# A change to a kernel

A Trainium2 kernel in raw Bass. Each change is traced through the code before it is run; then its result is given, and at the end why.

## The inputs

From the reference program:

~~~python
D_MODEL = 1024
BATCH = 1
SEQ = 512
DEPTH = 1
D_POOL = D_MODEL // 2
POOL_WINDOWS = (2, 4, 8, 16)
POOL_GROUP = D_POOL // len(POOL_WINDOWS)
D_GLA_V = D_MODEL // 2
GLA_HEADS = 4
GLA_DK = (D_GLA_V // 2) // GLA_HEADS
GLA_DV = D_GLA_V // GLA_HEADS
GLA_RANK = 16
GATE_NORM = 16.0
GLA_CHUNK = 64
D_IN = D_POOL + 2 * GLA_HEADS * GLA_DK + 2 * D_GLA_V + 2 * GLA_RANK
N_EXPERTS = 32
N_GROUPS = 4
EXPERTS_PER_GROUP = N_EXPERTS // N_GROUPS
TOP_K = 2
D_FF = 512
MOE_BLOCK = 512
EPS = 1e-6
kernel_name = "hybrid_pool_gla_groupmoe_adaln_encoder"
_drawn_inputs = setup_inputs
def setup_inputs(seed: int = 0) -> dict:
    key = jax.random.key(seed)
    ks = jax.random.split(key, 20)
    f32 = jnp.float32
    nrm = lambda k, shape, scale: jax.random.normal(k, shape, f32) * scale
    L, D = DEPTH, D_MODEL
    return {
        "x": nrm(ks[0], (BATCH, SEQ, D), 1.0),
        "c": nrm(ks[1], (BATCH, D), 1.0),
        "w_mod": nrm(ks[2], (L, D, 6 * D), 0.5 * D ** -0.5),
        "b_mod": nrm(ks[3], (L, 6 * D), 0.02),
        "w_in": nrm(ks[4], (L, D, D_IN), D ** -0.5),
        "w_pool": nrm(ks[5], (L, len(POOL_WINDOWS), POOL_GROUP, POOL_GROUP), POOL_GROUP ** -0.5),
        "pool_scale": 1.0 + nrm(ks[6], (L, D_POOL), 0.02),
        "w_gk_up": nrm(ks[7], (L, 2, GLA_RANK, GLA_HEADS * GLA_DK), GLA_RANK ** -0.5),
        "b_gk": nrm(ks[8], (L, 2, GLA_HEADS * GLA_DK), 0.1),
        "gla_norm_g": 1.0 + nrm(ks[9], (L, GLA_DV), 0.02),
        "w_out": nrm(ks[10], (L, D, D), D ** -0.5),
        "w_router": nrm(ks[11], (D, N_EXPERTS), D ** -0.5),
        "b_router": nrm(ks[12], (N_EXPERTS,), 0.01),
        "w1": nrm(ks[13], (L, N_EXPERTS, D, D_FF), D ** -0.5),
        "w3": nrm(ks[14], (L, N_EXPERTS, D, D_FF), D ** -0.5),
        "w2": nrm(ks[15], (L, N_EXPERTS, D_FF, D), D_FF ** -0.5),
        "final_g": 1.0 + nrm(ks[16], (D,), 0.02),
    }
def setup_inputs(seed=0):
    import zlib
    import numpy as np
    out = dict(_drawn_inputs(seed))
    spreads = {}
    factors = {'pool_scale': 5.452, 'b_gk': 4.255, 'gla_norm_g': 4.331, 'final_g': 2.869}
    for name, (base, spread) in spreads.items():
        noise = np.random.default_rng([zlib.crc32(name.encode()), seed]).standard_normal(out[name].shape)
        drawn = base * np.exp(spread * noise) if base else spread * noise
        out[name] = __import__('jax').numpy.asarray(drawn.astype(out[name].dtype))
    for name, factor in factors.items():
        out[name] = (out[name] * factor).astype(out[name].dtype)
    return out
~~~

## The kernel

This version passes the check below. Parts that the changes do not touch are left out, as marked.

~~~python
from contextlib import ExitStack
import numpy as np
import concourse.bass as bass
from concourse import mybir
F32 = mybir.dt.float32
F32R = mybir.dt.float32r
BF16 = mybir.dt.bfloat16
I32 = mybir.dt.int32
ALU = mybir.AluOpType
ACT = mybir.ActivationFunctionType
AX_X = mybir.AxisListType.X
P = 128
D = 1024
S = 512
KD = D // P
# ... lines 16 to 23 left out
E_N, G_N, EPG = 32, 4, 8
DFF = 512
KF = DFF // P
EPS = 1e-6
CAP = 64
PAIRS = E_N // 2
ROUNDS = S // CAP
UNIT = 4096
RING = 8
SLOTS = 9
# ... lines 34 to 37 left out
XTRA = S * 2 // CAP
HALVES_FIRST = (0, 2, 4, 6, 1, 3, 5, 7)
AHEAD = 2
BUFS = 4
# ... lines 42 to 57 left out
def constants():
# ... lines 59 to 61 left out
    cp[:, 128:192] = 1 + np.arange(CAP)[None]
    cp[:, 192:200] = -CAP * np.arange(ROUNDS)[None]
# ... lines 64 to 97 left out
STREAM = dict(m0=0, m2=1, u=2, m1=3, m3=0, qk=1, m4=MIDDLE, v=3, g=0, m5=2, m6=1, m7=3, wo0=2, wo1=1, m8=3, m9=0,
              m10=3, m11=0)
SUMMED = ["m4", "m5", "m6", "m7", "m10", "m11"]
# ... lines 101 to 103 left out
SPLIT = ["u", "qk", "v", "g", "wo0", "wo1"]
# ... lines 105 to 118 left out
PRE_USES = [list(STREAM.values()).count(i) for i in range(SLOTS)]
def build(nc, A, out, g2_row, x1_row):
    ctx = ExitStack()
    with ctx:
        def sb(name, shape, dt=F32):
            return ctx.enter_context(nc.sbuf_tensor(name, shape, dt))
        def sem(name):
            return ctx.enter_context(nc.semaphore(name))
        first = (nc.sbuf_base + 63) // 64 * 64
        total = RING * UNIT + 4 * UNIT + 3 * D + 976
        def place(name, at, shape, dt=F32):
# ... lines 130 to 133 left out
            return nc.alloc_sbuf_tensor_at(name, shape, dt, offset=first + 4 * at)
        assert first + 4 * total <= nc.sbuf_usable_end
        X1, BIG, MID, LOW = (RING * UNIT + i * UNIT for i in range(4))
        YA = RING * UNIT + 4 * UNIT
# ... lines 138 to 156 left out
        y_hi = place("y_hi", YA, [P, D], F32R)
        y_raw = place("y_raw", YA + D, [P, D])
        y_lo = place("y_lo", YA + D, [P, D], F32R)
# ... lines 160 to 170 left out
        slot_tok = place("slot_tok", BIG + D, [P, BUFS, S], F32R)
# ... lines 172 to 191 left out
        w_slot = take(BUFS + 1)
        row_of = take(BUFS + 1).bitcast(I32)
# ... lines 194 to 262 left out
        hid_t = low[:, 3584:4096].rearrange("p (k s) -> p k s", k=KF)
        bank = [ctx.enter_context(nc.psum_tensor(f"bank{i}", [P, 512], F32)) for i in range(8)]
        def sems(names):
            return [sem(n) for n in names.split()]
        landed = [sem(f"landed{i}") for i in range(SLOTS)]
        x_in = [sem(f"x_in{t}") for t in range(NT)]
        cols_in, ident_in, keep_in, tmp_in, small_in, wr_in, bias_rows_in, bias_in, g2bias_in, mod_summed, consts_kept = sems(
            "cols_in ident_in keep_in tmp_in small_in wr_in bias_rows_in bias_in g2bias_in mod_summed consts_kept")
        job_done, out_scalar, out_vector = sems("job_done out_scalar out_vector")
        vector_chain, pool_chain = sems("vector_chain pool_chain")
        cs_ready, cb_ready, ssq_ready, std_ready, xn_ready = sems("cs_ready cb_ready ssq_ready std_ready xn_ready")
        h_mixed, h_parts, wr_parts, w_hi_ready, w_lo_ready, chunk_used = sems("h_mixed h_parts wr_parts w_hi_ready w_lo_ready chunk_used")
        cat_hi_ready, cat_lo_ready, h2_saved = sems("cat_hi_ready cat_lo_ready h2_saved")
        pads_zero, pooled, neg_abs, gate_exp, softplus, b_ready = sems("pads_zero pooled neg_abs gate_exp softplus b_ready")
        exp_ready, qe_ready, kd_ready, att_zero = sems("exp_ready qe_ready kd_ready att_zero")
        ss_done, ss_root, rst_ready, cat_ready, mix_scaled, h2_scaled, h2_ready, lgt_done, lgt_out, chosen = sems(
            "ss_done ss_root rst_ready cat_ready mix_scaled h2_scaled h2_ready lgt_done lgt_out chosen")
        g2_zero, rows_zero, moe_init = sems("g2_zero rows_zero moe_init")
        ident_rounded = sem("ident_rounded")
        rank_cols, p_ready, gath, turned, xg_ready, pt_psum, pt_ready, w_ready = sems(
            "rank_cols onehot_ready gathered turned xg_ready pt_psum pt_ready w_ready")
        a_done, sil_ready, hid_ready, t_done, hidt_ready = sems(
            "up_done sil_ready hid_ready hid_transposed hidt_ready")
        y_done, yf_ready, yh_ready, yl_ready, c_done, acc_done = sems(
            "down_done yf_ready yh_ready yl_ready combined acc_done")
        listed, x_weights, x_rank, x_hot, x_slots, x_cols, x_pt, x_gath, x_turn, x_xg, x_up, x_sil, x_hid = sems(
            "extra_listed extra_weights extra_rank extra_hot extra_slots extra_cols extra_slots_ready extra_gathered extra_turned extra_xg extra_up extra_silu extra_hid")
        x_t, x_ht, x_down, x_yf, x_yh, x_yl, x_c, x_added, x_end, lists_chain = sems(
# ... lines 291 to 296 stand in the diff
            return w.rearrange("(k p) n -> p k n", p=P)
        def unit(slot, k):
            if slot == MIDDLE:
                return mid.rearrange("p (k n) -> p k n", k=k)
            return ring[:, slot, :].rearrange("p (k n) -> p k n", k=k)
        def pre_source(name):
            if name[0] == "m":
                i = int(name[1:])
                return rows(w_mod)[:, :, i * 512:(i + 1) * 512]
            if name[:2] == "wo":
                i = int(name[2:])
                return rows(w_out)[:, :, i * 512:(i + 1) * 512]
            i = dict(u=0, qk=1, v=2, g=3)[name]
            return rows(w_in)[:, :, i * 512:(i + 1) * 512]
        UNITS, XUNIT = [], []
        for p_ in range(PAIRS):
            UNITS += [(p_, k_) for k_ in range(UPP)]
            if p_ == XPAIR:
                XUNIT = list(range(len(UNITS), len(UNITS) + XUNITS))
                UNITS += [(None, k_) for k_ in range(XUNITS)]
        FIRST = [UNITS.index((p_, 0)) for p_ in range(PAIRS)]
        tail_slot = UNITS.index((PAIRS - 2, 4)) % SLOTS
        assert all(n_ % SLOTS != tail_slot for n_ in range(FIRST[PAIRS - 1], len(UNITS)))
        tail_fg = ring[:, tail_slot, 0:D]
# ... lines 321 to 326 stand in the diff
        def full(eng, name):
            eng.wait_ge(job_done, JOB[name] + 1)
            return bank[JOB[name] % 8]
        def read_out(eng, name):
            if name in OUT_SCALAR:
                eng.wait_ge(out_scalar, OUT_SCALAR.index(name) + 1)
            else:
                eng.wait_ge(out_vector, OUT_VECTOR.index(name) + 1)
        def count_of_blocks(eng):
            return eng.value_load(extra_n[0:1, 0:1], min_val=0, max_val=XTRA)
        def further_rounds(eng, go_on, begin=None):
            blocks = count_of_blocks(eng)
            with eng.If(blocks > 0):
                go_on(0)
                with eng.If(blocks > 1):
                    with eng.Fori(1, XTRA) as j:
                        with eng.If(blocks > j):
                            if begin is not None:
                                begin(j)
                            go_on(j)
        def used_up(eng, name):
            if name[:2] == "wo":
                eng.wait_ge(job_done, JOB[f"{name}3"] + 1)
            elif name in SUMMED:
                eng.wait_ge(mod_summed, KD * (SUMMED.index(name) + 1))
            elif name in SPLIT:
                count = KD * (SPLIT.index(name) + 1)
                eng.wait_ge(w_hi_ready, count)
                eng.wait_ge(w_lo_ready, count)
            else:
                eng.wait_ge(job_done, JOB["mr" + name[1:]] + 1)
        @block.sync
        def _(sp):
            x_r = A["x"][0].rearrange("(t p) n -> p t n", p=P)
            sp.dma_start(cols, A["cols"]).then_inc(cols_in, 16)
            for t in range(NT):
                sp.dma_start(x1[:, t, :], x_r[:, t, :]).then_inc(x_in[t], 16)
            for name, slot in STREAM.items():
                if arrival(name) > 1:
                    used_up(sp, [n for n in NAMES if STREAM[n] == slot][arrival(name) - 2])
# ... lines 367 to 378 stand in the diff
                elif n == 6:
                    sp.wait_ge(job_done, JOB["o3"] + 1)
                    sp.wait_ge(ss_done, 1)
                elif n == 7:
                    sp.wait_ge(job_done, JOB["mb11"] + 1)
                    sp.wait_ge(consts_kept, 1)
                elif n == PRE_SLOTS:
                    sp.wait_ge(job_done, JOB["wo13"] + 1)
                elif n == MIDDLE:
                    sp.wait_ge(job_done, JOB["hT31"] + 1)
                    sp.wait_ge(h2_saved, 16 * NT)
                    sp.wait_ge(gath, 16)
                expert_unit(n)
            sp.wait_ge(moe_init, 1)
            sp.wait_ge(listed, 1)
            blocks_ahead = sp.value_load(extra_n[0:1, 1:2], min_val=AHEAD, max_val=XTRA + AHEAD)
            def slot_used_up(n):
                p, k = UNITS[n]
                if p is None:
                    sp.wait_ge(x_down if k == 2 else x_up, blocks_ahead)
                elif k < 4:
                    sp.wait_ge(a_done, 2 * p + (1 + k // 2))
                else:
                    sp.wait_ge(y_done, 2 * p + 2)
            def extra_units(j):
                e = sp.value_load(extra_e[0:1, bass.ds(j, 1)], min_val=0, max_val=E_N - 1)
                if not isinstance(j, int):
                    sp.wait_ge(x_down, j + AHEAD)
# ... lines 407 to 418 stand in the diff
            for t in range(NT):
                sp.wait_ge(fin, t + 1)
                sp.dma_start(out_r[:, t, :], acc[:, t, :]).then_inc(stored, 16)
            sp.wait_ge(stored, 16 * NT)
        def h2_tile(eng, t):
            eng.wait_ge(h2_ready, t + 1)
        def partial_bank(t):
            return bank[JOB[f"hT{t // 2}{t % 2}"] % 8]
        @block.tensor
        def _(pe):
            mm = nc.tensor.matmul
            todo = iter(JOBS)
            def start(name):
                assert next(todo) == name, name
                j = JOB[name]
                if j >= 8:
                    read_out(pe, JOBS[j - 8])
                return bank[j % 8]
            def slot_in(name, k=KD):
                slot = STREAM[name]
                pe.wait_ge(landed[slot], 16 * arrival(name))
                return unit(slot, k)
            def mod_rows(i, b=None):
                if b is None:
                    b = start(f"mr{i}")
                w = slot_in(f"m{i}")
                for k in range(KD):
                    j = k % 4
                    last = mm(b[32 * j:32 * j + 32, :], cb[:, k, :], w[:, k, :], start=k < 4, stop=k >= 4,
                              tile_position=(0, 32 * j), skip_group_check=True)
                last.then_inc(job_done, 1)
            def mod_columns(b, i):
                read_out(pe, f"mr{i}")
                for j in range(4 * i, 4 * i + 4):
                    last = mm(b[:, j:j + 1], modr[:, j * P:(j + 1) * P], quarter, start=True, stop=True)
# ... lines 454 to 484 left out
            def three(out_, hi, lo, w_h, w_l, k, stop, stationary_w):
                for n, (x_, y_) in enumerate(((hi, w_h), (hi, w_l), (lo, w_h))):
                    lhs, rhs = (y_, x_) if stationary_w else (x_, y_)
                    last = mm(out_, lhs, rhs, start=k == 0 and n == 0, stop=stop and n == 2)
# ... lines 489 to 495 left out
            def product(unit_name, names, a_hi, a_lo, stationary_w, ready=None):
                banks = []
                for k in range(KD):
# ... lines 499 to 501 left out
                    if ready is not None:
                        ready(k)
                    for i in range(4):
                        if k == 0:
                            banks.append(start(names[i]))
                        b = banks[i]
                        s_ = slice(i * P, (i + 1) * P)
# ... lines 509 to 526 left out
            for i in range(4):
                b = start(f"gk{i}")
                mm(b[:, :], wup[:, i // 2, (i % 2) * P:(i % 2 + 1) * P], r_t, start=True, stop=True).then_inc(job_done, 1)
            product("v", [f"v{i}" for i in range(4)], h_hi, h_lo, False)
            for g in range(4):
# ... lines 532 to 534 left out
                mm(b[:, :], wpool[:, g, :], up[:, o + left:o + left + S], start=True, stop=True).then_inc(job_done, 1)
            product("g", [f"g{i}" for i in range(4)], h_hi, h_lo, True)
            for d in range(2):
                for pr in range(2):
                    b = start(f"kdt{d}{pr}")
                    pe.wait_ge(kd_ready, 2 * d + pr + 1)
                    for t in range(NT):
                        c = slice(t * P, (t + 1) * P)
                        last = nc.tensor.transpose(b[:, c], kd[:, d, pr, c], ident)
                    last.then_inc(job_done, 1)
            for d in range(2):
                for pr in range(2):
                    b = [start(f"att{d}{2 * pr + hh}") for hh in range(2)]
                    pe.wait_ge(qe_ready, 2 * d + pr + 1)
                    for t in range(NT):
                        c = slice(t * P, (t + 1) * P)
                        for hh in range(2):
                            r = slice(hh * DK, (hh + 1) * DK)
                            last = mm(b[hh][:, c], ke[r, d, pr, c], qe[r, d, pr, c], start=True, stop=True)
# ... lines 554 to 556 left out
            def updates(d, pr):
                read_out(pe, f"kdt{d}{pr}")
                b = [start(f"upd{d}{pr}{par}") for par in range(2)]
                for t in range(NT):
                    for hh in range(2):
                        for par in range(2):
                            r = slice(par * CHUNK, (par + 1) * CHUNK)
                            h = 2 * pr + hh
                            last = mm(b[par][hh * DK:(hh + 1) * DK, t * P:(t + 1) * P],
# ... lines 566 to 569 left out
            def summed_rows(i):
# ... lines 571 to 573 left out
                mm(b[:, :], ones, mod_sum[n], start=True, stop=True).then_inc(job_done, 1)
            def outputs(pr):
# ... lines 576 to 578 left out
                for t in range(NT):
                    for hh in range(2):
                        h = 2 * pr + hh
                        mm(b[hh][:, t * P:(t + 1) * P], v_s[:, t, h * DV:(h + 1) * DV], att[:, h, t * P:(t + 1) * P],
# ... lines 583 to 589 left out
                    for n, (d, ch, si) in enumerate(parts):
                        c = slice(ch * CHUNK, (ch + 1) * CHUNK)
                        for hh in range(2):
                            r = slice(hh * DK, (hh + 1) * DK)
                            last = mm(b[hh][:, c], st[d][r, pr, si, :], qe[r, d, pr, c], start=False, stop=n == len(parts) - 1)
# ... lines 595 to 607 left out
            for i in (8, 9):
                b = start(f"mb{i}")
                read_out(pe, f"mr{i}")
                mm(b[:, :], sel, mrow[:, i - 8, :], start=True, stop=True).then_inc(job_done, 1)
            squares = bank[JOB["rb3"] % 8]
            def sums_of_squares():
                for h in range(HEADS):
                    read_out(pe, f"o{h}")
                    last = mm(squares[32 * h:32 * h + 32, :], ones[:, 0:32], sq[:, h, :], start=True, stop=True,
                              tile_position=(0, 32 * h), skip_group_check=True)
                last.then_inc(ss_done, 1)
            def norms_spread():
                pe.wait_ge(rst_ready, 1)
                for h in range(HEADS):
                    b = norm_banks[h]
                    r_ = slice(32 * h, 32 * h + 32)
                    mm(b[:, :], sel[r_, :], rst[r_, :], start=True, stop=True, tile_position=(32 * h, 0)).then_inc(job_done, 1)
# ... lines 625 to 635 left out
            def second_half(t):
                b = start(f"wo1{t}")
                s_ = slice(t * P, (t + 1) * P)
# ... lines 639 to 648 left out
            def router(t):
                read_out(pe, f"hT{t}1")
                for k in range(KD):
                    j = k % 4
                    last = mm(partial_bank(t)[32 * j:32 * j + 32, 0:P], wrt[:, k, :], h2t[:, k, t * P:(t + 1) * P],
                              start=k < 4, stop=k >= 4, tile_position=(0, 32 * j), skip_group_check=True)
                last.then_inc(lgt_done, 1)
            def logits(t):
                pe.wait_ge(lgt_out, max(t, 1) + 1)
                return mm(lg[:, t * E_N:(t + 1) * E_N], logits_t[:, t * P:(t + 1) * P], fold_r, start=True, stop=True)
# ... lines 659 to 682 left out
            h2_transposed(2)
            router(1)
            unread(6, wo13_bank)
            pe.wait_ge(lgt_out, 1)
            h2_transposed(3)
            router(2)
            start("lg")
            logits(0)
            logits(1)
            router(3)
            logits(2)
            logits(3).then_inc(job_done, 1)
            unread(62, wo13_bank)
            b = start("rk")
            pe.wait_ge(chosen, 1)
            for t in range(NT):
                for u in range(t + 1):
                    last = mm(b[:, t * E_N:(t + 1) * E_N], lower_b if u == t else ones_b, chosen_b[:, u, :],
                              start=u == 0, stop=u == t)
            last.then_inc(job_done, 1)
            b = start("cnt")
            for u in range(NT):
                last = mm(b[:, 0:E_N], ones_b, chosen_b[:, u, :], start=u == 0, stop=u == NT - 1)
            last.then_inc(job_done, 1)
            pe.wait_ge(out_vector, len(OUT_VECTOR))
            pe.wait_ge(out_scalar, len(OUT_SCALAR))
# ... lines 709 to 714 stand in the diff
                by_k = rows_[:, :].rearrange("s (p k) -> s k p", k=KD)
                for k in range(KD):
                    g = (G0, G1)[k // 4]
                    last = nc.tensor.transpose(g[:, (k % 4) * P:(k % 4 + 1) * P], by_k[:, k, :], ident)
                    if k % 4 == 3:
                        last.then_inc(done, 1)
            def turn_hid():
                by_k = hid.rearrange("s (p k) -> s k p", k=KF)
                for k in range(KF):
                    last = nc.tensor.transpose(TB[:, k * P:(k + 1) * P], by_k[:, k, :], ident)
                return last
            def slots_to_partitions():
                for e in range(2):
                    for t in range(NT):
                        mm(A1[e * CAP:(e + 1) * CAP, 0:5], onehot[:, t, e * CAP:(e + 1) * CAP],
                           pair_cols[:, t, e, :], start=t == 0, stop=t == NT - 1)
# ... lines 731 to 739 stand in the diff
                                  unit(n % SLOTS, KD)[:, k, :], start=k == 0, stop=k == KD - 1)
                return last
            def down_half(n0, hf):
                bk = (Y0, Y1)[hf]
                for k in range(KF):
                    for e in range(2):
                        n = n0 + 4 + e
                        last = mm(bk[e * CAP:(e + 1) * CAP, :], hid_t[:, k, e * CAP:(e + 1) * CAP],
# ... lines 748 to 753 stand in the diff
                mm(bk[:, :], slot_tok[:, buf, t * P:(t + 1) * P], hi[:, c], start=True, stop=False)
                return mm(bk[:, :], slot_tok[:, buf, t * P:(t + 1) * P], lo[:, c], start=False, stop=True)
            def extra_up_product(xb):
                for k in range(KD):
                    for at_, w in ((0, 1), (1, 0)):
                        c = slice(at_ * CAP, (at_ + 1) * CAP)
                        last = mm(A1[c, :], xb[:, k, c], unit(XUNIT[w] % SLOTS, KD)[:, k, :], start=k == 0, stop=k == KD - 1)
                return last
            def extra_down_product():
                for k in range(KF):
                    for hf in range(2):
                        last = mm(Y0[hf * CAP:(hf + 1) * CAP, :], hid_t[:, k, 0:CAP],
                                  unit(XUNIT[2] % SLOTS, KF)[:, k, hf * 512:(hf + 1) * 512],
                                  start=k == 0, stop=k == KF - 1)
                return last
            def extra_combine_group(g, bk):
                t, hf = g // 2, g % 2
                r = slice(hf * CAP, (hf + 1) * CAP)
                mm(bk[:, :], extra_slots[r, t * P:(t + 1) * P], extra_y_hi[r, :], start=True, stop=False)
                return mm(bk[:, :], extra_slots[r, t * P:(t + 1) * P], extra_y_lo[r, :], start=False, stop=True)
            def turn(q):
                pe.wait_ge(gath, 16 * q + 16)
                turn_rows(xg_rows, turned)
            pe.wait_ge(moe_init, 1)
            pe.wait_ge(ident_rounded, 1)
            unread(7, Y0)
            pe.wait_ge(p_ready, 1)
            slots_to_partitions().then_inc(pt_psum, 1)
            unread(5, Y0)
            pe.wait_ge(p_ready, 2)
            pe.wait_ge(pt_ready, 1)
            pe.wait_ge(w_ready, 1)
            slots_to_partitions().then_inc(pt_psum, 1)
            unread(42, Y0)
            turn(0)
            def extra_begin(j):
                pe.wait_ge(pt_ready, XPAIR + 2)
                pe.wait_ge(w_ready, XPAIR + 2)
                pe.wait_ge(x_hot, j + 1)
                slots_to_partitions().then_inc(x_slots, 1)
            def pair(p):
                n0 = FIRST[p]
                before = p > 0
# ... lines 797 to 802 stand in the diff
                def combine(groups):
# ... lines 804 to 810 stand in the diff
                    pe.wait_ge(x_cols, 1)
                    pe.wait_ge(x_pt, 1)
                if before:
                    pe.wait_ge(sil_ready, p)
                weights(0)
                up_product(n0, xg[:, p % 2], 0).then_inc(a_done, 1)
                if p == XPAIR + 1:
                    pe.wait_ge(x_end, pe.value_load(extra_n[0:1, 1:2], min_val=AHEAD, max_val=XTRA + AHEAD))
                if before:
                    pe.wait_ge(yl_ready, 2 * p)
                    pe.wait_ge(pt_ready, p + 1 + min(to_come, 1))
                    pe.wait_ge(hidt_ready, p)
                    combine(range(4))
                    pe.wait_ge(hid_ready, p)
                weights(1)
                up_product(n0, xg[:, p % 2], 1).then_inc(a_done, 1)
                if before:
                    combine(range(4, 8))
                    pe.wait_ge(acc_done, 8 * p - 8 + 5)
                pe.wait_ge(hid_ready, p + 1)
                turn_hid().then_inc(t_done, 1)
                if nxt > 1:
                    pe.wait_ge(p_ready, p + 3)
                    if before:
                        pe.wait_ge(acc_done, 8 * p - 8 + 6)
                    else:
                        pe.wait_ge(pt_ready, 2)
                    pe.wait_ge(sil_ready, p + 1)
                    slots_to_partitions().then_inc(pt_psum, 1)
                if nxt > 0:
                    turn(p + 1)
# ... lines 842 to 850 stand in the diff
                p = XPAIR
                xb = xg[:, p % 2]
                pe.wait_ge(xg_ready, 2 * p + 4)
                pe.wait_ge(x_gath, 16 * j + 16)
                turn_rows(xg_rows, x_turn)
                pe.wait_ge(x_cols, j + 1)
                pe.wait_ge(x_xg, 2 * j + 2)
                pe.wait_ge(x_weights, 48 * j + 48)
                extra_up_product(xb).then_inc(x_up, 1)
                pe.wait_ge(x_hid, j + 1)
                turn_hid().then_inc(x_t, 1)
                pe.wait_ge(x_ht, j + 1)
                pe.wait_ge(yl_ready, 2 * p + 2)
                extra_down_product().then_inc(x_down, 1)
                pe.wait_ge(x_yl, j + 1)
                pe.wait_ge(x_pt, j + 1)
                for i, g in enumerate(HALVES_FIRST):
                    extra_combine_group(g, BLOCK_BANKS[i]).then_inc(x_c, 1)
                pe.wait_ge(x_added, 8 * j + 2)
                if not isinstance(j, int):
                    pe.wait_ge(x_added, 8 * j + 8)
            pe.wait_ge(listed, 1)
            for p in range(PAIRS):
                pair(p)
                if p == XPAIR:
# ... lines 876 to 881 stand in the diff
                combine_group(g, (PAIRS - 1) % BUFS, y_hi, y_lo, EXTRA_BANKS[i]).then_inc(c_done, 1)
        def part_free(eng, c):
            if c >= DEPTH:
                u, k = divmod(c - DEPTH, KD)
                if k < KD - 1:
                    eng.wait_ge(chunk_used, (KD - 1) * u + k + 1)
                else:
                    eng.wait_ge(job_done, JOB[LAST_JOB[u]] + 1)
        def wo_part_free(eng, c):
            hf, k = divmod(c - 4 * KD, KD)
            if hf == 0:
                eng.wait_ge(job_done, JOB["g3"] + 1)
            elif k < KD - 1:
                eng.wait_ge(chunk_used, (KD - 1) * 4 + k + 1)
            else:
                eng.wait_ge(job_done, JOB["wo03"] + 1)
        def raw_chunk(c):
            slot = STREAM[SPLIT[c // KD]]
            return unit(slot, KD)[:, c % KD, :]
        @block.scalar
        def _(act):
            a = nc.scalar.activation
            act.dma_start(cp, A["const_keep"]).then_inc(ident_in, 16)
            act.wait_ge(cols_in, 16)
            a(cs, col["c"], ACT.Silu).then_inc(cs_ready, 1)
            for t in range(NT):
                act.wait_ge(x_in[t], 16)
# ... lines 909 to 914 left out
            def high_parts(c0, c1):
                for c in range(c0, c1):
                    name = SPLIT[c // KD]
                    if c % KD == 0 or c == c0:
                        act.wait_ge(landed[STREAM[name]], 16 * arrival(name))
# ... lines 920 to 1039 left out
            def partial_sums(t):
                act.wait_ge(lgt_done, t + 1)
                c = slice(t * P, (t + 1) * P)
# ... lines 1043 to 1066 left out
            A1, A3, TB, Y0, Y1, G0, G1, CA = bank
            slots_bank = CA[:, :].bitcast(BF16)[:, 0:S]
            def take_turned(buf, hf):
                return nc.scalar.copy(xg[:, buf, 4 * hf:4 * hf + 4, :].rearrange("p k s -> p (k s)"), (G0, G1)[hf][:, :])
# ... lines 1071 to 1084 left out
            def pair(p):
                to_come = PAIRS - 1 - p
# ... lines 1087 to 1091 left out
                nc.scalar.copy(hid_t.rearrange("p k s -> p (k s)"), TB[:, :]).then_inc(hidt_ready, 1)
                if to_come > 1:
                    take_slots(p + 2, (p + 2) % BUFS)
                if to_come > 0:
# ... lines 1096 to 1098 left out
                for hf in range(2):
                    c = slice(hf * 512, (hf + 1) * 512)
                    act.wait_ge(yf_ready, 2 * p + 1 + hf)
                    nc.scalar.copy(y_hi[:, c], y_raw[:, c]).then_inc(yh_ready, 1)
            def extra_go_on(j):
# ... lines 1104 to 1107 left out
                a(sil[0:CAP, :], A1[CAP:2 * CAP, :], ACT.Silu).then_inc(x_sil, 1)
                act.wait_ge(x_t, j + 1)
                nc.scalar.copy(hid_t.rearrange("p k s -> p (k s)"), TB[:, :]).then_inc(x_ht, 1)
# ... lines 1111 to 1113 left out
            for p in range(PAIRS):
# ... lines 1115 to 1119 left out
            for t in range(NT):
                act.wait_ge(acc_done, 8 * (PAIRS - 1) + HALVES_FIRST.index(2 * t + 1) + 1)
# ... lines 1122 to 1125 left out
        def _(dve):
# ... lines 1127 to 1143 left out
            def mod_cols(half):
                b = full(dve, f"mcol{half}")
                sh, sc = slice(4 * half, 4 * half + 4), slice(8 + 4 * half, 12 + 4 * half)
# ... lines 1147 to 1178 left out
            def mod_steps(n0, n1):
                for n in range(n0, n1):
                    i, k = divmod(n, KD)
                    slot = STREAM[SUMMED[i]]
                    if k == 0:
                        dve.wait_ge(landed[slot], 16 * arrival(SUMMED[i]))
# ... lines 1185 to 1190 left out
                    v.scalar_tensor_tensor(mod_sum[i], unit(slot, KD)[:, k, :], cs[:, k:k + 1], mod_sum[i],
# ... lines 1192 to 1229 left out
            def mod_row(i):
                b = full(dve, f"mb{i}")
                c = slice((i % 2) * 512, (i % 2 + 1) * 512)
                dst = (g1b, sh2b, sc2b, g2b)[(i - 4) // 2]
                if dst is sc2b:
# ... lines 1235 to 1296 left out
            def residual(hf, t):
                b = full(dve, f"wo{hf}{t}")
                c = slice(hf * 512, (hf + 1) * 512)
# ... lines 1300 to 1341 left out
            def first_of(onehot_out, values, target, n, iota_n, taken=None):
                link(v.tensor_tensor(onehot_out, values, target.unsqueeze(2).to_broadcast([P, NT, n]), ALU.is_equal))
                link(v.scalar_tensor_tensor(onehot_out, onehot_out, -100.0, iota_n, ALU.mult, ALU.add))
                if taken is not None:
                    link(v.scalar_tensor_tensor(onehot_out, taken, 1000.0, onehot_out, ALU.mult, ALU.add))
                link(v.tensor_reduce(rt_m, onehot_out, AX_X, ALU.min))
                link(v.tensor_tensor(onehot_out, onehot_out, rt_m.unsqueeze(2).to_broadcast([P, NT, n]), ALU.is_equal))
            link(v.tensor_reduce(rt_top, rt_gs, AX_X, ALU.max))
            first_of(rt_goh, rt_gs, rt_top, G_N, iota_g)
            goh4 = rt_goh.unsqueeze(3).to_broadcast(big4)
            link(v.tensor_tensor(gview(rt_tmp), gview(rt_sel), goh4, ALU.mult))
            link(v.tensor_reduce(rt_in, gview(rt_tmp).rearrange("p t g e -> p t e g"), AX_X, ALU.add))
            link(v.tensor_tensor(rt_srt, rt_srt, goh4, ALU.mult))
            link(v.tensor_reduce(rt_t12, rt_srt[:, :, :, 0:2].rearrange("p t g e -> p t e g"), AX_X, ALU.add))
            first_of(rt_oh1, rt_in, rt_t12[:, :, 0], EPG, iota_e)
            first_of(rt_oh2, rt_in, rt_t12[:, :, 1], EPG, iota_e, taken=rt_oh1)
            link(v.tensor_tensor(rt_oh1, rt_oh1, rt_oh2, ALU.add))
            link(v.tensor_tensor(gview(rt_a), goh4, rt_oh1.unsqueeze(2).to_broadcast(big4), ALU.mult))
            v.tensor_copy(chosen_b, rt_a).then_inc(chosen, 1)
            link(v.tensor_tensor(gwt[:, :, 0:E_N], rt_a, rt_s, ALU.mult))
            link(v.tensor_reduce(rt_m, gwt[:, :, 0:E_N], AX_X, ALU.add))
            link(v.reciprocal(rt_m, rt_m))
            weights = gwt[:, :, 0:E_N]
            link(v.tensor_tensor(weights, weights, rt_m.unsqueeze(2).to_broadcast([P, NT, E_N]), ALU.mult))
            b = full(dve, "rk")
            v.scalar_tensor_tensor(rankm[:, :, 0:E_N], b[:, 0:NT * E_N].rearrange("p (t e) -> p t e", t=NT), 1.0, rt_a,
                                   ALU.add, ALU.mult).then_inc(out_vector, 1)
            b = full(dve, "cnt")
            v.tensor_copy(held, b[:, 0:E_N]).then_inc(out_vector, 1)
            dve.wait_ge(out_vector, len(OUT_VECTOR))
            for i in range(3):
                link(v.tensor_copy(w_parts[:, :, 0:E_N, i], weights))
                if i < 2:
# ... lines 1375 to 1380 stand in the diff
            def one_hot(ranks, weights, off, cols_ready, cols_count):
                v.tensor_scalar(rank_pair, ranks, off, None, ALU.add).then_inc(cols_ready, 1)
                v.tensor_copy(pair_cols[:, :, :, 0:3], weights)
                dve.wait_ge(cols_ready, cols_count)
                return v.tensor_tensor(onehot[:, :, :].rearrange("p t (e s) -> p (t e) s", e=2),
                                       rank_pair.rearrange("p t e -> p (t e)").unsqueeze(2).to_broadcast([P, NT * 2, CAP]),
                                       iota8, ALU.is_equal)
            def one_hot_pair(q):
                e = slice(2 * q, 2 * q + 2)
                return one_hot(rankm[:, :, e], w_parts[:, :, e, :], 0.0, rank_cols, q + 1).then_inc(p_ready, 1)
            def to_columns(buf):
                v.tensor_reduce(w_slot[:, buf:buf + 1], A1[:, 0:3], AX_X, ALU.add)
                return v.tensor_scalar(row_of[:, buf:buf + 1], A1[:, 3:4], A1[:, 4:5], float(S), ALU.add, ALU.add)
            def slot_columns(q, buf):
                dve.wait_ge(pt_psum, q + 1)
                to_columns(buf).then_inc(w_ready, 1)
            def weighted(raw, buf, hf):
                c = slice(hf * 512, (hf + 1) * 512)
                return v.scalar_tensor_tensor(raw[:, c], (Y0, Y1)[hf][:, :], w_slot[:, buf:buf + 1], g2b[:, c], ALU.mult, ALU.mult)
            def low_part(lo, raw, hi, hf):
                c = slice(hf * 512, (hf + 1) * 512)
                return v.tensor_tensor(lo[:, c], raw[:, c], hi[:, c].bitcast(F32), ALU.subtract)
            def add_group(g, bk):
                t, hf = g // 2, g % 2
                c = slice(hf * 512, (hf + 1) * 512)
                return v.tensor_tensor(acc[:, t, c], acc[:, t, c], bk[:, :], ALU.add)
# ... lines 1407 to 1413 stand in the diff
            slot_columns(0, 0)
            one_hot_pair(1)
            slot_columns(1, 1)
            n_lists = [0]
            def then(ins):
                n_lists[0] += 1
                ins.then_inc(lists_chain, 1)
                dve.wait_ge(lists_chain, n_lists[0])
            rounds_off = offs[:, 1:ROUNDS].unsqueeze(1).to_broadcast([P, E_N, ROUNDS - 1])
            j_plus_1 = iota[:, 0:XTRA]
            j_by_e = j_plus_1.unsqueeze(2).to_broadcast([P, XTRA, E_N])
            then(v.scalar_tensor_tensor(over, held.unsqueeze(2).to_broadcast([P, E_N, ROUNDS - 1]), -1.0, rounds_off,
                                        ALU.mult, ALU.is_lt))
            v.memset(one32, 1.0)
            then(v.tensor_reduce(blocks, over, AX_X, ALU.add))
            then(v.tensor_tensor_scan(blocks_to, one32, blocks, 0.0, ALU.mult, ALU.add))
            then(v.tensor_tensor(before_j, blocks_to.unsqueeze(1).to_broadcast([P, XTRA, E_N]), j_by_e, ALU.is_lt))
            then(v.tensor_reduce(list_e, before_j, AX_X, ALU.add))
            v.tensor_scalar(extra_e, list_e, float(E_N - 1), None, ALU.min)
            then(v.tensor_tensor(before_j, before_j, blocks.unsqueeze(1).to_broadcast([P, XTRA, E_N]), ALU.mult))
            then(v.tensor_reduce(list_r, before_j, AX_X, ALU.add))
            then(v.tensor_tensor(list_r, j_plus_1, list_r, ALU.subtract))
            v.tensor_scalar(extra_r, list_r, float(ROUNDS - 1), None, ALU.min)
            v.tensor_copy(extra_n[:, 0:1], blocks_to[:, E_N - 1:E_N])
            v.tensor_scalar(extra_n[:, 1:2], blocks_to[:, E_N - 1:E_N], float(AHEAD), None, ALU.add).then_inc(listed, 1)
            def extra_begin(j):
                e = dve.value_load(extra_e[0:1, bass.ds(j, 1)], min_val=0, max_val=E_N - 1)
# ... lines 1441 to 1444 left out
                to_columns(BUFS).then_inc(x_cols, 1)
            def pair(p):
                to_come = PAIRS - 1 - p
                if to_come > 1:
# ... lines 1449 to 1457 left out
                if to_come > 1:
                    slot_columns(p + 2, (p + 2) % BUFS)
                if p == XPAIR - 1:
                    extra_begin(0)
                for hf in range(2):
                    dve.wait_ge(y_done, 2 * p + 1 + hf)
                    weighted(y_raw, p % BUFS, hf).then_inc(yf_ready, 1)
                    dve.wait_ge(yh_ready, 2 * p + 1 + hf)
                    low_part(y_lo, y_raw, y_hi, hf).then_inc(yl_ready, 1)
            def extra_go_on(j):
                buf = BUFS
                dve.wait_ge(x_sil, j + 1)
                v.tensor_tensor(hid[0:CAP, :], sil[0:CAP, :], A1[0:CAP, :], ALU.mult).then_inc(x_hid, 1)
                dve.wait_ge(x_down, j + (AHEAD + 1))
                for hf in range(2):
                    r_ = slice(hf * CAP, (hf + 1) * CAP)
                    ins = v.scalar_tensor_tensor(extra_y_raw[r_, :], Y0[r_, :], w_slot[r_, buf:buf + 1],
# ... lines 1475 to 1479 left out
                for i, g in enumerate(HALVES_FIRST):
                    dve.wait_ge(x_c, j * 8 + (i + 1))
                    add_group(g, BLOCK_BANKS[i]).then_inc(x_added, 1)
                dve.wait_ge(x_added, 8 * j + 8)
                dve.sem_inc(x_end, 1)
            for p in range(PAIRS):
# ... lines 1486 to 1488 left out
            for i, g in enumerate(HALVES_FIRST):
                dve.wait_ge(c_done, 8 * (PAIRS - 1) + i + 1)
                add_group(g, EXTRA_BANKS[i]).then_inc(acc_done, 1)
# ... lines 1492 to 1499 left out
        def _(pool):
# ... lines 1501 to 1547 left out
            def extra_gather(j):
                pool.wait_ge(x_cols, j + 1)
                pool.wait_ge(turned, 2 * XPAIR + 4)
                gather(xg_rows, BUFS).then_inc(x_gath, 16)
                pool.wait_ge(x_turn, 2 * j + 2)
            for q in range(PAIRS):
# ... lines 1554 to 1556 left out
                gather(xg_rows, q % BUFS).then_inc(gath, 16)
# ... lines 1558 to 1597 left out
~~~

## The check

Each version is built for the chip and then run in the instruction-level simulator with its race detector on. The run must end, and the outputs must be finite and agree with the reference within bounds. A version can fail by a data race, a semaphore race, a deadlock, NaN or inf, wrong values, a read of memory that it has not written, or a refusal by the build. The simulator fills memory that was never written with NaN and refuses most reads of bytes that still belong to an earlier tile. The race detector takes semaphore waits and drains, with what follows from them, as order. Queue order serves between TensorE's matmuls and transposes, except in the row-tile case below; on another engine it does not order a compute instruction's write after an earlier compute instruction's read, whatever the distance. It also counts as data races, when nothing orders them, two engines on one PSUM bank and 32-partition quadrant, reads included; two matmuls from different row tiles of one tiling mode into one bank and quadrant; and two Pool instructions in which different Q7 cores both read or both write the same 16 partitions, the cores being counted from each operand's start partition. A wait on an engine's compute instruction covers its earlier compute instructions. Most reads of SBUF or PSUM bytes last written under another tensor's name are refused, padding included.

## Change 1, to the kernel above

~~~diff
--- before.py
+++ after.py
@@ -291,6 +291,7 @@
             "extra_transposed extra_hidt extra_down extra_yf extra_yh extra_yl extra_combined extra_added extra_end lists_chain")
         fin_table, tail_in, fin_ssq, fin_std, fin_rec, fin, stored = sems(
             "fin_table tail_in fin_ssq fin_std fin_rec fin stored")
+        first_half = [sem(f"first_half{i}") for i in range(4)]
         block = ctx.enter_context(nc.Block())
         w_mod, w_in, w_out = A["w_mod"][0], A["w_in"][0], A["w_out"][0]
         def rows(w):
@@ -321,6 +322,7 @@
         w1_r = A["w1"][0].rearrange("e (p k) n -> p e k n", p=P)
         w3_r = A["w3"][0].rearrange("e (p k) n -> p e k n", p=P)
         w2_r = A["w2"][0].rearrange("e (p k) n -> p e k n", p=P)
+        LAST_HALVES = range(len(UNITS) - 4, len(UNITS))
         def landed_at(n):
             slot = n % SLOTS
             return 16 * (PRE_USES[slot] + len([m for m in range(slot, n + 1, SLOTS) if UNITS[m][0] is not None]))
@@ -367,12 +369,14 @@
                 elif slot == MIDDLE:
                     sp.wait_ge(job_done, JOB["xT7"] + 1)
                 sp.dma_start(unit(slot, KD), pre_source(name)).then_inc(landed[slot], 16)
-            def expert_unit(n):
+            def expert_unit(n, half=None):
                 slot = n % SLOTS
                 pair, k = UNITS[n]
                 e = 2 * pair + k % 2
                 w, kk = ((w1_r, KD), (w3_r, KD), (w2_r, KF))[k // 2]
-                sp.dma_start(unit(slot, kk), w[:, e, :, :]).then_inc(landed[slot], 16)
+                r = slice(0, kk) if half is None else slice(half * kk // 2, (half + 1) * kk // 2)
+                first = half == 0 and n in LAST_HALVES
+                sp.dma_start(unit(slot, kk)[:, r, :], w[:, e, r, :]).then_inc(first_half[n - LAST_HALVES[0]] if first else landed[slot], 16)
             for n in (3, 6, 2, 0, 7, 1, 4, 5, 8):
                 if n < PRE_SLOTS:
                     used_up(sp, [m for m in NAMES if STREAM[m] == n][-1])
@@ -407,12 +411,18 @@
                 for n, w, kk in zip(XUNIT, (w1_r, w3_r, w2_r), (KD, KD, KF)):
                     src = w[:, bass.ds(e, 1), :, :].rearrange("p e k n -> p (e k) n")
                     sp.dma_start(unit(n % SLOTS, kk), src).then_inc(x_weights, 16)
-            for n in range(SLOTS, len(UNITS)):
+            for n in range(SLOTS, LAST_HALVES[0]):
                 slot_used_up(n - SLOTS)
                 if n not in XUNIT:
                     expert_unit(n)
                 elif n == XUNIT[-1]:
                     further_rounds(sp, extra_units)
+            for n in (LAST_HALVES[0], LAST_HALVES[2]):
+                slot_used_up(n - SLOTS)
+                slot_used_up(n + 1 - SLOTS)
+                for half in range(2):
+                    for e in range(2):
+                        expert_unit(n + e, half)
             sp.wait_ge(y_done, 2 * (PAIRS - 1))
             sp.dma_start(tail_fg, A["final_g"].rearrange("(a n) -> a n", a=1).to_broadcast([P, D])).then_inc(tail_in, 16)
             out_r = out[0].rearrange("(t p) n -> p t n", p=P)
@@ -709,6 +719,7 @@
             A1, A3, TB, Y0, Y1, G0, G1, CA = bank
             slots_bank = CA[:, :].bitcast(BF16)
             SUM_BANKS = (TB, CA, Y0, Y1)
+            LAST_SUM_BANKS = (TB, CA, G0, G1)
             EXTRA_BANKS = (TB, CA, A1, A3, G0, G1, Y1, Y0)
             BLOCK_BANKS = (A1, A3, TB, CA, G0, G1, Y1, Y0)
             def turn_rows(rows_, done):
@@ -731,9 +742,17 @@
                 for t in range(NT):
                     last = nc.tensor.transpose(slots_bank[:, t * P:(t + 1) * P], onehot[:, t, :], ident_b[:, :])
                 return last
+            def half_landed(n, half):
+                for e in range(2):
+                    if half == 0:
+                        pe.wait_ge(first_half[n + e - LAST_HALVES[0]], 16)
+                    else:
+                        pe.wait_ge(landed[(n + e) % SLOTS], landed_at(n + e))
             def up_product(n0, xb, w):
                 bk = (A1, A3)[w]
                 for k in range(KD):
+                    if n0 + 2 * w in LAST_HALVES and k % (KD // 2) == 0:
+                        half_landed(n0 + 2 * w, k // (KD // 2))
                     for e in range(2):
                         n = n0 + 2 * w + e
                         last = mm(bk[e * CAP:(e + 1) * CAP, :], xb[:, k, e * CAP:(e + 1) * CAP],
@@ -748,6 +767,17 @@
                                   unit(n % SLOTS, KF)[:, k, hf * 512:(hf + 1) * 512],
                                   start=k == 0, stop=k == KF - 1)
                 return last
+            def last_down(n0):
+                for half in range(2):
+                    half_landed(n0 + 4, half)
+                    for hf in range(2):
+                        for k in range(half * KF // 2, (half + 1) * KF // 2):
+                            for e in range(2):
+                                last = mm((Y0, Y1)[hf][e * CAP:(e + 1) * CAP, :], hid_t[:, k, e * CAP:(e + 1) * CAP],
+                                          unit((n0 + 4 + e) % SLOTS, KF)[:, k, hf * 512:(hf + 1) * 512],
+                                          start=k == 0, stop=k == KF - 1)
+                        if half == 1:
+                            last.then_inc(y_done, 1)
             def combine_group(g, buf, hi, lo, bk):
                 t, hf = g // 2, g % 2
                 c = slice(hf * 512, (hf + 1) * 512)
@@ -797,6 +827,8 @@
                 to_come = PAIRS - 1 - p
                 nxt = min(to_come, 2)
                 def weights(k):
+                    if k > 0 and to_come == 0:
+                        return
                     for e in range(2):
                         n = n0 + 2 * k + e
                         pe.wait_ge(landed[n % SLOTS], landed_at(n))
@@ -804,7 +836,8 @@
                     for g in groups:
                         if g >= 4:
                             pe.wait_ge(acc_done, 8 * p - 8 + (g - 3))
-                        combine_group(g, (p - 1) % BUFS, y_hi, y_lo, SUM_BANKS[g % 4]).then_inc(c_done, 1)
+                        banks = SUM_BANKS if to_come > 0 else LAST_SUM_BANKS
+                        combine_group(g, (p - 1) % BUFS, y_hi, y_lo, banks[g % 4]).then_inc(c_done, 1)
                 pe.wait_ge(xg_ready, 2 * p + 2)
                 pe.wait_ge(w_ready, p + 1 + min(to_come, 1))
                 if p == XPAIR:
@@ -842,9 +875,12 @@
                 if p == XPAIR - 1:
                     extra_begin(0)
                 weights(2)
-                if before:
+                if before and to_come > 0:
                     pe.wait_ge(acc_done, 8 * p)
                 pe.wait_ge(hidt_ready, p + 1)
+                if to_come == 0:
+                    last_down(n0)
+                    return
                 for hf in range(2):
                     down_half(n0, hf).then_inc(y_done, 1)
             def extra_go_on(j):
@@ -876,6 +912,7 @@
                     further_rounds(pe, extra_go_on, extra_begin)
             pe.wait_ge(pt_ready, PAIRS)
             pe.wait_ge(sil_ready, PAIRS)
+            pe.wait_ge(acc_done, 8 * (PAIRS - 1))
             for i, g in enumerate(HALVES_FIRST):
                 if i % 4 == 0:
                     pe.wait_ge(yl_ready, 2 * PAIRS - 1 + i // 4)
@@ -1375,6 +1412,7 @@
                     link(v.tensor_tensor(weights, weights, w_parts[:, :, 0:E_N, i], ALU.subtract))
             A1, A3, TB, Y0, Y1, G0, G1, CA = bank
             SUM_BANKS = (TB, CA, Y0, Y1)
+            LAST_SUM_BANKS = (TB, CA, G0, G1)
             EXTRA_BANKS = (TB, CA, A1, A3, G0, G1, Y1, Y0)
             BLOCK_BANKS = (A1, A3, TB, CA, G0, G1, Y1, Y0)
             iota8 = iota.unsqueeze(1).to_broadcast([P, NT * 2, CAP])
@@ -1407,7 +1445,7 @@
             def add_up(p, groups):
                 for g in groups:
                     dve.wait_ge(c_done, 8 * p - 8 + (g + 1))
-                    add_group(g, SUM_BANKS[g % 4]).then_inc(acc_done, 1)
+                    add_group(g, (SUM_BANKS if p < PAIRS - 1 else LAST_SUM_BANKS)[g % 4]).then_inc(acc_done, 1)
             dve.wait_ge(job_done, len(JOBS))
             dve.wait_ge(out_scalar, len(OUT_SCALAR))
             one_hot_pair(0)
~~~

### Trace

1. Hunks in order.
 - Four semaphores `first_half0..3`.
 - `LAST_HALVES`, the last four units.
 - `expert_unit(n, half)`: a k slice per DMA; the first half increments `first_half`, the rest `landed[slot]`.
 - The sync loop is cut short; the last units load in pairs, half by half.
 - `LAST_SUM_BANKS = (TB, CA, G0, G1)` on TensorE.
 - `half_landed`, called from `up_product`.
 - `last_down`: Y0 and Y1, halves interleaved, `y_done`.
 - `weights(k)` returns early for k > 0 in the last pair.
 - `combine` picks its banks by `to_come`.
 - The `acc_done` wait before the last down product goes; `last_down` runs and `pair` returns.
 - `acc_done >= 8 * (PAIRS - 1)` is added before the final combine.
 - VectorE gets the same bank tuple and uses it in `add_up`.

2. Unit numbers. PAIRS is 16. `w1`, `w3`, `w2` for two experts make six units a pair, and `XUNIT` holds three, so 99 units in all. XPAIR's value is left out, but `pe.wait_ge(xg_ready, 2 * p + 4)` at XPAIR keeps it below 15. So FIRST[15] = 93 and `LAST_HALVES` = 95..98: 95, 96 are w3 and 97, 98 are w2. Their slots are 5, 6, 7 and 8 (MIDDLE). The tail slot is (14,4) = 91 or 88, slot 1 or 7. Slot 7 would need XPAIR = 14, where the printed assertion would fail against unit 97. So XPAIR is below 14 and the tail slot is 1, disjoint from 3..8.

3. Are slots overwritten while still read? For n = 95 sync waits on units 86 and 87, for n = 97 on 88 and 89. With XPAIR < 13, 86 is (13,5): `y_done >= 28`; 87 and 88 are (14,0), (14,1): `a_done >= 29`; 89 is (14,2): `a_done >= 30`. All four old contents are covered before any of the new DMAs. With XPAIR = 13, 86 is the extra w2 and the wait is `x_down`; also covered.

4. Could grouping those waits deadlock? Unit 95 now also waits for pair 14's first up product. That product needs units 87 and 88, issued in the first loop, which runs 9..94. Pair 14's remaining units 89..92 are issued there too, and the last wait, `a_done >= 30`, needs only pair 14. No cycle.

5. DMA halves. For kk = 8 the slices are 0:4 and 4:8; for kk = 4 they are 0:2 and 2:4. The two destinations are disjoint, and each row keeps 128 partitions. Unit 98 goes through `unit(8, 4)`, the `mid` view, sliced alike. The local name `first` in `expert_unit` does not touch the outer SBUF offset. `pair, k = UNITS[n]` is local as before.

6. Semaphore values. Each `first_half` gets one DMA, 16. `landed_at(95)` counts unit 95 once, and only its second half increments `landed[5]` by 16. Could the two halves share a count? They are on different semaphores, which is the arrangement advised by the Trainium skill's DMA page, where two DMAs in flight on one semaphore can satisfy a wait early. The previous use of `landed[5]` was waited for by TensorE before the product that released the slot. About 120 semaphores are declared in all, against the 256 on the core, of which some are reserved.

7. TensorE waits on data. In pair 15, `weights(0)` covers 93 and 94. `weights(1)` returns; `up_product(93, .., 1)` has n0 + 2w = 95, so at k = 0 it waits for `first_half[0]` and `[1]`, at k = 4 for `landed[5]` and `landed[6]`. For w = 0, 93 is outside the range. For pair 14 the test gives 87 and 89 (no hit). `last_down` waits on `first_half[2]`, `[3]` before k = 0, 1 and `landed[7]`, `[8]` before k = 2, 3. The halves match the slices of step 5.

8. Accumulation in `last_down`. Order: Y0 k 0..1, Y1 k 0..1, Y0 k 2..3 (`y_done` 31), Y1 k 2..3 (`y_done` 32). Does opening Y1 disturb Y0's open group? The PSUM page gives `first_mm` a zero region of one bank by the written quadrants; Y1 is another bank. Within a bank, e = 0 covers partitions 0–63 and e = 1 covers 64–127, so each start clears only its own quadrants. `stop` falls at k = 3 for each. VectorE reads Y0 after 31 while TensorE writes Y1: separate banks.

9. Y0 and Y1 before that: the last readers are pair 14's `weighted`. TensorE passed `yl_ready >= 30` in pair 15, and each `low_part` follows its `weighted` through `yf_ready` and `yh_ready`. Sums of pair 13 in these banks ended at `acc_done >= 112`, waited for in pair 14. The removed wait of 120 protected Y0/Y1 from pair 15's sums, which no longer use them.

10. G0 and G1 as sum banks. `turn(15)` wrote them during pair 14; `take_turned` reads them. Is that read finished when g = 2 writes G0? `pe.wait_ge(xg_ready, 2 * p + 2)` = 32 at the head of pair 15 closes it. No further turn follows (`nxt` = 0). TB: `hidt_ready >= 15` stands before `combine(range(4))`. CA: `pt_ready >= 16` for the slot copy, and `acc_done >= 112`, waited for in pair 14, for the adds that read it there. The second four wait on `acc_done` 113..116, which are the adds from TB, CA, G0 and G1 in that order; VectorE chooses the same tuple by `p < PAIRS - 1`.

11. `turn_hid` writes TB after `acc_done >= 117`, the add of g = 4, which used TB. The adds of g = 5, 6, 7 may still read CA, G0, G1 during `last_down`, which touches only Y0 and Y1.

12. Overwriting y_raw, y_lo, y_hi. `weighted` for pair 15 waits for `y_done >= 31`, a later TensorE matmul than every combine of pair 15, and matmuls complete in program order. The low and high parts follow in that chain.

13. Final combine: TB, CA, A1, A3, G0, G1, Y1, Y0. The new `acc_done >= 120` frees TB, CA, G0 and G1 of sums; `hidt_ready >= 16` frees TB of its copy; `sil_ready` 16 and `hid_ready` 16 free A1 and A3; `yl_ready` 32 at i = 4 precedes Y1 and Y0. Deadlock on 120? The printed add loop needs only `c_done` up to 120, issued before `last_down`. VectorE's placement of `add_up` is left out, but the old wait for 120 before the down product required those adds ahead of its `y_done` wait.

14. Name risk: `half_landed` indexes `first_half`. A function of that name inside the left-out TensorE lines would shadow it; none is printed, and the verdict does not rest on one.

15. No fault stands. The riskiest new access is the sum written to G0 and G1 in pair 15, closed by `pe.wait_ge(xg_ready, 2 * p + 2)`, with `pe.wait_ge(acc_done, 8 * (PAIRS - 1))` closing their next reuse. The forecast is a pass.

Verdict before the run: it passes the check (chance of passing: 88 in 100).

### Result

The version passed the check. It also gave the right result on a Trainium2 chip.

## Why change 1 passed

A near version failed with a semaphore race:

~~~text
SemaphoreRace: PE (I-3826) waits for semaphore $105 landed5 >= 176, which can be met by SP (I-404) (incremented it to 176) and also by SP (I-406) (incremented it to 192): on hardware the wait may pass after either.
~~~

From that version to this one:

~~~diff
--- before.py
+++ after.py
@@ -292,4 +292,5 @@
         fin_table, tail_in, fin_ssq, fin_std, fin_rec, fin, stored = sems(
             "fin_table tail_in fin_ssq fin_std fin_rec fin stored")
+        first_half = [sem(f"first_half{i}") for i in range(4)]
         block = ctx.enter_context(nc.Block())
         w_mod, w_in, w_out = A["w_mod"][0], A["w_in"][0], A["w_out"][0]
@@ -325,6 +326,5 @@
         def landed_at(n):
             slot = n % SLOTS
-            loads = [2 if m in LAST_HALVES else 1 for m in range(slot, n + 1, SLOTS) if UNITS[m][0] is not None]
-            return 16 * (PRE_USES[slot] + sum(loads))
+            return 16 * (PRE_USES[slot] + len([m for m in range(slot, n + 1, SLOTS) if UNITS[m][0] is not None]))
         def full(eng, name):
             eng.wait_ge(job_done, JOB[name] + 1)
@@ -376,5 +376,6 @@
                 w, kk = ((w1_r, KD), (w3_r, KD), (w2_r, KF))[k // 2]
                 r = slice(0, kk) if half is None else slice(half * kk // 2, (half + 1) * kk // 2)
-                sp.dma_start(unit(slot, kk)[:, r, :], w[:, e, r, :]).then_inc(landed[slot], 16)
+                first = half == 0 and n in LAST_HALVES
+                sp.dma_start(unit(slot, kk)[:, r, :], w[:, e, r, :]).then_inc(first_half[n - LAST_HALVES[0]] if first else landed[slot], 16)
             for n in (3, 6, 2, 0, 7, 1, 4, 5, 8):
                 if n < PRE_SLOTS:
@@ -744,5 +745,8 @@
             def half_landed(n, half):
                 for e in range(2):
-                    pe.wait_ge(landed[(n + e) % SLOTS], landed_at(n + e) - 16 * (1 - half))
+                    if half == 0:
+                        pe.wait_ge(first_half[n + e - LAST_HALVES[0]], 16)
+                    else:
+                        pe.wait_ge(landed[(n + e) % SLOTS], landed_at(n + e))
             def up_product(n0, xb, w):
                 bk = (A1, A3)[w]
~~~

The easiest place to break is the pair of half DMAs into each of the last four slots. SP issues both without waiting between them, and TensorE wants to start on the first half alone.

The near version put both on `landed[slot]` and waited at `landed_at(n + e) - 16 * (1 - half)`. For unit 95 (slot 5) its `loads` summed to 12, so the waits were 176 and 192. SP's I-404 raises `landed5` to 176 and I-406 to 192, with nothing ordering them, so the message says that PE's wait for 176 can be met by either. The Trainium skill's DMA page states the rule: with two DMAs in flight on one semaphore, early engine completions of the second can fill the count before the first has landed.

Here the first half increments `first_half[n - LAST_HALVES[0]]`, waited at 16, and only the second increments `landed[slot]`. `landed_at(95)` counts unit 95 once, giving 176, met by that second half alone.

The other exposed place, sums moved to G0 and G1 after the `acc_done` wait before the last down product was dropped, is held by `pe.wait_ge(xg_ready, 2 * p + 2)` before their first use and `pe.wait_ge(acc_done, 8 * (PAIRS - 1))` before the next.

The trace in hindsight. The forecast was right. Step 6 decided it: it asked whether the halves share a count and closed that with the separate semaphores, which is the line the near version lacked. Steps 9, 10, 11 and 13 closed the bank moves. Recounted: 99 units, `LAST_HALVES` 95 to 98 in slots 5 to 8, `y_done` 31 and 32, `acc_done` 113 to 117 and 120, and 120 declared semaphores all agree. Step 3 overstates one point: the wait for unit 89, `a_done >= 30`, comes after the DMAs of units 95 and 96 are issued, so each old content is covered before the DMAs into its own slot, not all four before any new DMA. The slots are safe all the same. Steps 2 and 3 covered the unprinted value of `XPAIR` by cases; step 13's placement of `add_up` and step 14's doubt over a shadowing name rested on left-out lines, and the passing run settles both.

To carry over. When one load is split into two DMAs so that a consumer can start on the first part, check that each part in flight increments its own semaphore, and that the old count function still counts only the DMAs that increment the old one.
